# A change to a kernel

A Trainium2 kernel in Tile. Each change is traced through the code before it is run; then its result is given, and at the end why.

## The inputs

From the reference program:

~~~python
D_MODEL = 1024
BATCH = 1
SEQ = 512
DEPTH = 1
D_MIX = D_MODEL
D_CONF = D_MIX // 4
D_ATT = D_MIX // 4
D_SC = D_MIX // 4
D_POOL = D_MIX - D_CONF - D_ATT - D_SC
HEAD_DIM = 64
N_ATT_HEADS = D_ATT // HEAD_DIM
CONF_KERNEL = 31
SC_KERNEL = 3
POOL_WINDOWS = (2, 4, 8, 16)
N_POOL_GROUPS = len(POOL_WINDOWS)
POOL_GROUP_DIM = D_POOL // N_POOL_GROUPS
D_FF = 4 * D_MODEL
D_PLE = 256
Q_BLOCK = 128
EPS = 1e-6
SPLITS = (2 * D_CONF, D_ATT, D_ATT, D_ATT, N_ATT_HEADS, D_SC, D_SC, D_SC, D_POOL)
D_IN = sum(SPLITS)
SPLIT_IDX = tuple(int(s) for s in np.cumsum(SPLITS)[:-1])
HQ_A = 8
HKV_A = 2
DH_A = 64
WINDOW = 128
BLOCK_A = 128
H_B = 4
DK_B = 128
DV_B = 256
GK_RANK = 16
GATE_NORMALIZER = 16.0
CHUNK_B = 64
SUB_B = 16
D_FF_2 = 2816
CONV_W = 3
QA_W = HQ_A * DH_A
KVA_W = HKV_A * DH_A
QKB_W = H_B * DK_B
VB_W = H_B * DV_B
SPLITS_2 = (QA_W, KVA_W, KVA_W, QKB_W, QKB_W, VB_W, VB_W, GK_RANK, D_MODEL, D_MODEL)
_drawn_inputs = setup_inputs
def setup_inputs(seed=0):
    out = dict(first_inputs(seed))
    for name, value in second_inputs(seed + 1).items():
        if name != "x":
            out[name + "_2"] = value
    return out
def setup_inputs(seed=0):
    import zlib
    import numpy as np
    out = dict(_drawn_inputs(seed))
    spreads = {}
    factors = {'b_forget': 8.0,
     'conf_ln_g': 3.285,
     'conf_ln_b': 8.0,
     'pool_scale': 2.877,
     'g_ple_pre': 5.432,
     'ln_mix_g_2': 3.074,
     'q_norm_g_2': 8.0,
     'k_norm_g_2': 8.0,
     'sinks_2': 200.0,
     'b_gk_2': 7.726,
     'gla_norm_g_2': 7.176,
     'ln_ffn_g_2': 2.71,
     'conv_b_2': 8.0}
    for name, (base, spread) in spreads.items():
        noise = np.random.default_rng([zlib.crc32(name.encode()), seed]).standard_normal(out[name].shape)
        drawn = base * np.exp(spread * noise) if base else spread * noise
        out[name] = jnp.asarray(drawn.astype(out[name].dtype))
    for name, factor in factors.items():
        out[name] = (out[name] * factor).astype(out[name].dtype)
    return out
~~~

## The kernel

This version passes the check below. Parts that the changes do not touch are left out, as marked.

~~~python
import itertools
from contextlib import ExitStack
import numpy as np
import concourse.bacc as bacc
import concourse.bass as bass
import concourse.tile as tile
from concourse import mybir
from concourse.bass_utils import run_bass_kernel_spmd
F32 = mybir.dt.float32
F32R = mybir.dt.float32r
BF16 = mybir.dt.bfloat16
U8 = mybir.dt.uint8
# ... lines 13 to 15 left out
AX = mybir.AxisListType
P = 128
S = 512
D = 1024
KT = D // P
NB = S // P
# ... lines 22 to 29 left out
HCUT = (0, 11, 22, 32)
LEVELS = (64, 32, 16, 8, 4, 2, 1)
Z1 = dict(conf_a=0, conf_b=256, q=512, k=768, v=1024, f=1280, sc_h=1284, sc_b=1540, sc_c=1796, pool=2052)
Z2 = dict(qa=0, ka=512, va=640, qb=768, kb=1280, vb=1792, rb=2816, gk=3840, ga=3856, gb=4880)
_PRM = [
    ("g_mix_post", 8), ("g_mlp_pre", 8), ("g_mlp_post", 8), ("g_ple_pre", 8), ("g_ple_post", 8),
    ("g_mix_pre", 8), ("conf_dw", 2 * CONF_KERNEL), ("conf_ln_g", 2), ("conf_ln_b", 2), ("w_sc", 6),
    ("pool_scale", 2), ("b_forget", 4), ("pool_inv", 2), ("pool_cnt", 32),
# ... lines 38 to 48 left out
def weight_plan():
    plan = []
    def chunk(name, blocks, pool=False):
        plan.append((name, blocks, pool))
    def kouter(name, tiles, ks, per=2, pool=0):
        for n, i in enumerate(range(0, len(ks), per)):
            chunk(name, [(k, c) for k in ks[i : i + per] for c in tiles], pool and n % pool == pool - 1)
    def mtile(name, c, ks, per=8, pool=False):
        for i in range(0, len(ks), per):
            chunk(name, [(k, c) for k in ks[i : i + per]], pool)
    k8 = list(range(8))
    z = Z1
# ... lines 61 to 68 stand in the diff
            mtile("w_in", _range(z[n] + t * P), k8, pool=n != "sc_h")
    for t in range(2):
        mtile("w_in", _range(z["pool"] + t * P), k8, pool=t == 0)
    chunk("w_conf_pw", [(k, _range(m * P)) for m in range(2) for k in range(2)])
    kouter("w_out", [_range(m * P) for m in range(4)], [4, 5, 6, 7, 2, 3, 0, 1])
    for m in range(4, 8):
# ... lines 75 to 79 left out
    kouter("w_up", [_range(i * P) for i in range(4)], k8, pool=2)
# ... lines 81 to 86 left out
    kouter("w_ple_gate", [_range(i * P) for i in range(4)], k8, pool=2)
# ... lines 88 to 90 left out
    kouter("w_in_2", [_range(z["qa"] + j * 64, 64) + _range(z["qa"] + (4 + j) * 64, 64) for j in range(4)], k8, pool=2)
    mtile("w_in_2", _range(z["ka"]), k8)
    kouter("w_in_2", [_range(z["gk"], 16) + _range(z["va"]) + _range(z["vb"], 256)], k8)
    def head(h):
# ... lines 95 to 97 left out
        mtile("w_in_2", _range(z["qb"] + h * P), k8)
        mtile("w_in_2", _range(z["kb"] + h * P), k8)
# ... lines 100 to 116 left out
    kouter("w_out_2", [_range(i * P) for i in range(4)], k8)
    for m in range(4, 8):
        mtile("w_out_2", _range(m * P), k8)
    kouter("w_ffn_in_2", [_range(0), _range(D_FF_2), _range(P), _range(D_FF_2 + P)], k8)
# ... lines 121 to 138 left out
        self.bd, self.parts = bd, []
        self.a = None
    def add(self, src, scale=1.0, last=False, eng=None, first=False):
        bd = self.bd
        if self.a is None:
            self.a = bd.sp.tile([P, S], F32, tag="acc", name=bd.name("acc"), bufs=2)
            self.parts.append(self.a)
            if first:
                bd.nc.gpsimd.tensor_tensor(self.a, src, src, ALU.mult)
            else:
                bd.nc.scalar.activation(self.a, src, AF.Square, scale=scale)
            return
        q = bd.sp.tile([P, S], F32, tag="sq", name=bd.name("sq"), bufs=2)
        bd.nc.scalar.activation(q, src, AF.Square, scale=scale)
        if last:
            self.parts.append(q)
        else:
            (eng or bd.nc.vector).tensor_tensor(self.a, self.a, q, ALU.add)
class Builder:
    def __init__(self, tc, A, ctx):
        self.tc, self.nc, self.A, self.ctx = tc, tc.nc, A, ctx
# ... lines 160 to 162 left out
        self.sp = ctx.enter_context(tc.tile_pool(name="sp", bufs=1))
# ... lines 164 to 166 left out
    def name(self, s):
        self.n += 1
        return f"{s}_{self.n}"
    def load_consts(self):
# ... lines 171 to 181 left out
        self.ident, self.ucat, self.bsel = cf[:, 0:128], cf[:, 128:256], cf[:, 256:258]
        self.ones = c.tile([P, P], F32, name="ones")
# ... lines 184 to 188 left out
    def load_more_consts(self):
# ... lines 190 to 192 left out
        self.identb = c.tile([P, P], BF16, name="identb")
        nc.vector.tensor_copy(self.identb, self.ident)
        self.cmask = c.tile([P, P], BF16, name="cmask")
# ... lines 196 to 206 left out
        self.hlg = c.tile([P, 2], F32, name="hlg")
        nc.vector.tensor_scalar(self.hlg, self.p("conf_ln_g"), 0.5, None, ALU.mult)
        self.hlb = c.tile([P, 2], F32, name="hlb")
        nc.vector.tensor_scalar(self.hlb, self.p("conf_ln_b"), 0.5, None, ALU.mult)
# ... lines 211 to 216 left out
    def p(self, n, i=None, w=1):
        o, tot = PRM[n]
        if i is None:
            return self.prm[:, o : o + tot]
        return self.prm[:, o + i : o + i + w]
# ... lines 222 to 229 left out
    def _split(self, i):
# ... lines 231 to 235 left out
        with self.tc.high_priority():
            nc.scalar.activation(hi[:, :cols], raw[:, :cols], AF.Copy)
            eng = nc.gpsimd if PLAN[i][2] else nc.vector
            eng.tensor_tensor(lo[:, :cols], raw[:, :cols], hi[:, :cols].bitcast(F32), ALU.subtract)
        self.spl.append((hi, lo))
    def prefetch(self):
        while len(self.raws) < min(len(PLAN), self.wpos + LOAD_AHEAD):
            self._dma(len(self.raws))
        while len(self.spl) < min(len(PLAN), self.wpos + SPLIT_AHEAD):
            self._split(len(self.spl))
    def nextw(self, ahead=True):
        i = self.wpos
        self.wpos += 1
        if ahead:
            self.prefetch()
        while len(self.raws) <= i:
            self._dma(len(self.raws))
        while len(self.spl) <= i:
            self._split(len(self.spl))
        hi, lo = self.spl[i]
        out, c = [], 0
        for _, cols in PLAN[i][1]:
            out.append((hi[:, c : c + len(cols)], lo[:, c : c + len(cols)]))
            c += len(cols)
        return out
    def spawn(self, delay, gen):
        task = [self.clock + delay, gen]
        self.tasks.append(task)
        return task
    def tick(self, us):
        self.clock += us
        for task in list(self.tasks):
            if task[0] <= self.clock:
                self._step(task)
    def _step(self, task):
        d = next(task[1], None)
        if d is None:
            self.tasks.remove(task)
        else:
            task[0] = self.clock + d
    def finish(self, task):
        while task in self.tasks:
            self._step(task)
    def mm3(self, ps, w, x, first, last, **kw):
        mm = self.nc.tensor.matmul
        (wh, wl), (xh, xl) = w, x
        mm(ps, wl, xh, start=first, stop=False, **kw)
        mm(ps, wh, xh, start=False, stop=False, **kw)
        mm(ps, wh, xl, start=False, stop=last, **kw)
    def mm3_tok(self, ps, x, w, first, last):
        mm = self.nc.tensor.matmul
        (wh, wl), (xh, xl) = w, x
        mm(ps, xh, wl, start=first, stop=False)
        mm(ps, xh, wh, start=False, stop=False)
# ... lines 290 to 296 stand in the diff
        for i in range(0, len(ks), per):
# ... lines 298 to 303 stand in the diff
                        mm(pss[m], w[a * nm + m][0], xh, start=True, stop=False)
                    for m in range(nm):
                        mm(pss[m], w[a * nm + m][1], xh, start=False, stop=False)
                else:
                    for m in range(nm):
                        wh, wl = w[a * nm + m]
                        mm(pss[m], wl, xh, start=False, stop=False)
                        mm(pss[m], wh, xh, start=False, stop=False)
                self.tick(nm * 0.43)
                for m in range(nm):
                    wh, wl = w[a * nm + m]
                    mm(pss[m], wh, xl, start=False, stop=last)
                self.tick(nm * 0.215)
        return pss
    def mtile(self, xs, ks=range(8), per=8, ps=None):
        ps = self.mmps() if ps is None else ps
        ks = list(ks)
        for i in range(0, len(ks), per):
            w = self.nextw()
            for a, k in enumerate(ks[i : i + per]):
                self.mm3(ps, w[a], xs[k], i + a == 0, i + a == len(ks) - 1)
                self.tick(0.645)
        return ps
    def split(self, src, hi, lo, scale=None):
        nc = self.nc
        h32 = hi.bitcast(F32)
        if scale is None:
            nc.scalar.activation(hi, src, AF.Copy)
            nc.vector.tensor_tensor(lo, src, h32, ALU.subtract)
        else:
            nc.scalar.activation(hi, src, AF.Copy if isinstance(scale, float) else AF.Identity, scale=scale)
            nc.vector.scalar_tensor_tensor(lo, src, scale, h32, ALU.mult, ALU.subtract)
    def rsqrt(self, r, src, scale, between=lambda: None):
        V = self.nc.vector
        w = src.shape[1]
        x, t = (self.sp.tile([P, w], F32, tag=f"nr{i}{w}", name=self.name("nr"), bufs=2) for i in "xt")
        V.tensor_scalar(x, src, scale, EPS, ALU.mult, ALU.add)
# ... lines 341 to 348 left out
    def rstd_tok(self, parts, scale, sel=None, n=1, tag="rc", ptag="aux", sqrt=False):
        nc = self.nc
        sel = self.ones[:, :1] if sel is None else sel
        ps = self.aux("st", ptag)
        for i, a in enumerate(parts):
            for b in range(NB):
                self.mm(
                    ps[:, b * n : (b + 1) * n], a[:, b * P : (b + 1) * P], sel, start=(i == 0 and b == 0),
                    stop=(i == len(parts) - 1), skip_group_check=True,
                )
        r = self.sp.tile([P, NB * n], F32, tag=tag, name=self.name(tag), bufs=3)
        if sqrt:
            nc.scalar.activation(r, ps[:, : NB * n], AF.Sqrt, bias=self.eps, scale=scale)
            nc.vector.reciprocal(r, r)
        else:
            self.rsqrt(r, ps[:, : NB * n], scale)
        return r
    def diag(self, r, s):
        V = self.nc.vector
# ... lines 368 to 370 left out
        V.tensor_tensor(rl, r, rh.bitcast(F32), ALU.subtract)
        idb = self.ident.rearrange("p (o k) -> p o k", o=1).to_broadcast([P, n, P])
# ... lines 373 to 378 left out
    def bcast(self, r, ptag="aux"):
        ps = self.aux("bc", ptag)
        self.dgs()
        dg = self.dgh.bitcast(F32)
        idb = self.ident.rearrange("p (o k) -> p o k", o=1).to_broadcast([P, 2, P])
        for i in range(2):
            s = slice(i * 256, i * 256 + 256)
            rb = r[:, 2 * i : 2 * i + 2].rearrange("p (b o) -> p b o", o=1).to_broadcast([P, 2, P])
            self.nc.vector.tensor_tensor(dg[:, s].rearrange("p (b k) -> p b k", b=2), idb, rb, ALU.mult)
            self.mm(ps[:, s], self.ones, dg[:, s], start=True, stop=True)
        return ps
    def bcast_later(self, r, ptag, delay):
        self.dgs()
        self.diag(r, slice(0, S))
        yield delay
        ps = self.aux("bc", ptag)
        self.bcast_mm(ps, slice(0, S))
        return ps
    def dgs(self):
        self.dgh, self.dgl = (self.sp.tile([P, S], F32R, tag="dg" + i, name=self.name("dg"), bufs=1) for i in "hl")
    def to_sb(self, ps):
        R = self.sp.tile([P, S], F32, tag="rst", name=self.name("R"), bufs=1)
        self.nc.scalar.activation(R, ps, AF.Copy)
        return R
    def rchain(self, sq, scale, ptag="aux", sqrt=False):
# ... lines 404 to 409 stand in the diff
        hi = pool.tile([P, S], F32R, tag=tag + "h", name=self.name(tag + "h"), bufs=bufs)
        lo = pool.tile([P, S], F32R, tag=tag + "l", name=self.name(tag + "l"), bufs=bufs)
        return hi, lo
    def psum_phase(self, ctx, name, **tags):
        self.banks, self.cycle = {}, itertools.cycle(["mm"])
        for tag, bufs in tags.items():
            pool = self.tc.tile_pool(name=name + tag, bufs=bufs, space=bass.MemoryType.PSUM, reuse_waits="tile")
            self.banks[tag] = ctx.enter_context(pool)
    def aux(self, what, tag="aux"):
        return self.banks[tag].tile([P, S], F32, tag=tag, name=self.name(what))
    def mmps(self):
        return self.aux("mm", next(self.cycle))
    def post_norm(self, sq, mg, gpost, gpre, spill=None, fill=None):
        nc = self.nc
        sq2 = self.sumsq()
        xs = []
        V, SC = nc.vector, nc.scalar
        E = mybir.EngineType
        with self.tc.manual_schedule(engines={E.DVE, E.Activation, E.PE}):
            fill = fill() if fill else iter(())
            ev = [next(fill, None)]
            r = self.rstd_tok(sq.parts, 1.0 / D, ptag="sw", sqrt=True)
            ev.append(next(fill, None))
            R = self.bcast(r, "sw")
            ev += fill
            for m in range(8):
                if m < len(ev) and ev[m]:
                    ev[m]()
                V.scalar_tensor_tensor(mg[m], mg[m], gpost[:, m : m + 1], R, ALU.mult, ALU.mult)
                V.tensor_tensor(self.h[m], self.h[m], mg[m], ALU.add)
                hi, lo = self.pair(self.xp, "x", 8)
                xs.append((hi, lo))
                SC.activation(hi, self.h[m], AF.Identity, scale=self.p(gpre, m))
# ... lines 443 to 450 left out
    def lo_split(self, m, xs, gpre):
        hi, lo = xs[m]
        self.nc.vector.scalar_tensor_tensor(lo, self.h[m], self.p(gpre, m), hi.bitcast(F32), ALU.mult, ALU.subtract)
    def block1_mixer(self):
        nc, A = self.nc, self.A
        V, SC = nc.vector, nc.scalar
        hip = self.tc.high_priority
        with self.tc.tile_pool(name="m1", bufs=1) as pl, ExitStack() as ctx:
            self.psum_phase(ctx, "ps1", mm=4, lg=2, pt=1, aux=1)
            def t(tag, bufs, shape=None, dt=F32):
                return pl.tile(shape or [P, S], dt, tag=tag, name=self.name(tag), bufs=bufs)
            xs = []
            sq = self.sumsq()
            for k in range(8):
                hi, lo = self.pair(self.xp, "x", 8)
                self.split(self.h[k], hi, lo, self.p("g_mix_pre", k))
# ... lines 467 to 476 stand in the diff
                up = t("pad", 4, [P, S + 32])
                nc.gpsimd.memset(up[:, :30], 0.0)
                with hip():
                    V.tensor_tensor(th, pb, R, ALU.mult)
                    V.tensor_tensor(ga, pa, R, ALU.mult)
                SC.activation(th, th, AF.Tanh, scale=0.5)
                V.scalar_tensor_tensor(up[:, 30 : 30 + S], th, 1.0, ga, ALU.add, ALU.mult)
                conv.append(up)
            self.load_more_consts()
            wpool = t("wpool", 1, [P, 256])
            nc.sync.dma_start(wpool, A["wpool"])
            one256 = t("one256", 1, [P, P])
            V.memset(one256, 1.0 / 256.0)
            w = self.nextw() + self.nextw()
            vtok = t("vtok", 1, [P, NB, 256])
            lf = t("lf", 1, [P, NB, 4])
            for b in range(NB):
                ps = self.mmps()[:, :260]
# ... lines 495 to 558 stand in the diff
                with hip():
                    V.tensor_tensor(cs, pc, R, ALU.mult)
                V.tensor_tensor(cs, cs, R, ALU.mult)
                ph = self.mtile(xs)
                gp = t("pad", 4, [P, S + 32])
                nc.gpsimd.memset(gp[:, :2], 0.0)
                with hip():
                    V.tensor_tensor(gp[:, 2 : 2 + S], cs, ph, ALU.mult)
                pb = self.mtile(xs)
                y, bR = t("s", 4), t("s", 4)
                with hip():
                    V.tensor_tensor(bR, pb, R, ALU.mult)
                V.tensor_scalar(y, gp[:, 0:S], self.p("w_sc", 3 * i), None, ALU.mult)
                for j in (1, 2):
                    V.scalar_tensor_tensor(y, gp[:, j : j + S], self.p("w_sc", 3 * i + j), y, ALU.mult, ALU.add)
# ... lines 574 to 579 stand in the diff
                nc.gpsimd.memset(vp[:, :16], 0.0)
                with hip():
                    V.tensor_tensor(vp[:, 16 : 16 + S], pv, R, ALU.mult)
                s2 = t("pad2", 2, [P, S + 32])
                V.tensor_tensor(s2[:, 2 : 16 + S], vp[:, 2 : 16 + S], vp[:, 1 : 15 + S], ALU.add)
                s4 = t("pad2", 2, [P, S + 32])
                if i == 0:
                    V.tensor_tensor(s4[64:, 16 : 16 + S], s2[64:, 16 : 16 + S], s2[64:, 14 : 14 + S], ALU.add)
                    parts = ((0, s2), (64, s4))
                else:
# ... lines 590 to 594 left out
                    parts = ((0, s8), (64, s16))
                d = t("s", 4)
                hd = t("hd", 2, [P, 16])
                for o, s in parts:
                    V.scalar_tensor_tensor(
                        d[o : o + 64, :], s[o : o + 64, 16 : 16 + S], self.p("pool_inv", i)[o : o + 64],
                        vp[o : o + 64, 16 : 16 + S], ALU.mult, ALU.subtract,
# ... lines 602 to 611 stand in the diff
                u = t("cu", 2)
                V.tensor_scalar(u, up[:, 0:S], self.hconf[:, i * 31 : i * 31 + 1], None, ALU.mult)
# ... lines 614 to 646 stand in the diff
                SC.activation(mg[m], ps, AF.Copy)
# ... lines 648 to 654 stand in the diff
                evac(m, self.mtile(mix))
        return sq, mg
    def block1_mlp(self, sq, mg, spill):
        nc, A = self.nc, self.A
        V, SC = nc.vector, nc.scalar
        hip = self.tc.high_priority
        with self.tc.tile_pool(name="f1", bufs=1, reuse_waits="tile") as pl, ExitStack() as ctx:
            self.cycle = itertools.cycle(["mm"] * 4 + ["gl"] * 2)
            def t(tag, bufs, shape=None, dt=F32):
                return pl.tile(shape or [P, S], dt, tag=tag, name=self.name(tag), bufs=bufs)
            pe = []
            def ple_proj():
                p_ = self.nextw()
                w = self.nextw(False)
                for m in range(4):
                    ps = self.mmps()
                    for k in range(2):
                        self.mm3(ps, w[2 * m + k], p_[k], k == 0, k == 1)
                    e = t("pe", 8)
# ... lines 674 to 680 stand in the diff
                SC.activation(a, a, AF.Square)
                pr = self.pair(pl, "hid", HCUT[1])
                self.split(a, *pr)
                return pr
            hid = {}
            rt = self.spawn(19.0, self.rchain(sq, 1.0 / D, "sw", True))
            pss = self.kouter(4, xs)
            pss.append(self.mtile(xs))
            self.finish(rt)
            R = self.R
            sq = self.sumsq()
            for i, ps in enumerate(pss):
                hid[i] = up_evac(ps)
            for c in range(len(HCUT) - 1):
                ks = range(HCUT[c], HCUT[c + 1])
                for m in ks:
                    if m >= 5:
                        hid[m] = up_evac(self.mtile(xs))
                for m in range(8):
                    ps = self.mtile(hid, ks, 6)
                    if c == 0:
                        SC.activation(mg[m], ps, AF.Copy)
                    else:
                        V.tensor_tensor(mg[m], mg[m], ps, ALU.add)
                    if c == len(HCUT) - 2:
                        sq.add(mg[m], last=(m == 7))
            xs, sq = self.post_norm(sq, mg, self.p("g_mlp_post"), "g_ple_pre", fill=ple_proj)
            rt = self.spawn(19.0, self.rchain(sq, 1.0 / D, "sw", True))
            pss = self.kouter(4, xs)
            pss.append(self.mtile(xs))
            self.finish(rt)
            R = self.R
            sq = self.sumsq()
            def gate_evac(m, ps):
                a = t("s", 3)
                V.tensor_tensor(a, ps, R, ALU.mult)
                SC.activation(a, a, AF.Tanh, scale=0.5)
                V.scalar_tensor_tensor(pe[m], a, 1.0, pe[m], ALU.add, ALU.mult)
                sq.add(pe[m], 0.5, eng=nc.gpsimd)
            for m, ps in enumerate(pss):
                gate_evac(m, ps)
            gate_evac(5, self.mtile(xs))
            st, bc = self.aux("st", "sw"), self.aux("bc", "sw")
            self.dgs()
            r = self.sp.tile([P, NB], F32, tag="rc", name=self.name("rc"), bufs=3)
            parts = sq.parts + [self.sp.tile([P, S], F32, tag="sq", name=self.name("sq"), bufs=2) for _ in range(2)]
            def sums(i, hf):
                for b in (2 * hf, 2 * hf + 1):
                    self.mm(
                        st[:, b : b + 1], parts[i][:, b * P : (b + 1) * P], self.ones[:, :1], start=(i == 0 and b == 0),
                        stop=(i == 2), skip_group_check=True,
                    )
            def first_sums():
                sums(0, 0)
                sums(0, 1)
                yield from ()
# ... lines 737 to 772 left out
            last = [(self.mmps(), t("s", 3)) for m in (6, 7)]
# ... lines 774 to 779 left out
            task = self.spawn(1.3, chain(0))
# ... lines 781 to 795 left out
            def start(k, s):
                for m in range(4):
                    self.mm3(
                        zqp[m][:, s], w[4 * k + m], [x[:, s] for x in xs2[k]], k == 0 and s is ha, False,
                        skip_group_check=True,
# ... lines 801 to 805 left out
            task = self.spawn(0.0, chain(1))
# ... lines 807 to 821 left out
            sq = self.sumsq()
# ... lines 823 to 827 left out
            norm = self.spawn(7.0, self.rchain(sq, 1.0 / D, "gl"))
# ... lines 829 to 835 left out
    def block2_mixer(self, xs, norm, zqp, spill):
        nc, A = self.nc, self.A
        V, SC = nc.vector, nc.scalar
        hp = self.tc.high_priority
        with ExitStack() as ctx:
            pl = ctx.enter_context(self.tc.tile_pool(name="m2", bufs=1, reuse_waits="tile"))
            self.cycle = itertools.cycle(["mm"])
            gctx = ctx.enter_context(ExitStack())
            gl = gctx.enter_context(self.tc.tile_pool(name="m2g", bufs=1, reuse_waits="tile"))
            def t(tag, dt=F32):
                return (pl if tag in "wy" else gl).tile([P, S], dt, tag=tag, name=self.name(tag), bufs=BUFS2[tag])
            def g_(tag, bufs, shape, dt=F32):
                return gl.tile(shape, dt, tag=tag, name=self.name(tag), bufs=bufs)
            def tok_group(dst, n, per):
                pss = [self.mmps()[:, :n] for _ in range(NB)]
# ... lines 851 to 865 left out
            kps = self.mtile(xs, ps=self.aux("mm", "sw"))
            self.finish(norm)
            rc, R = self.rc, self.R
# ... lines 869 to 906 left out
            def log_gates():
# ... lines 908 to 912 left out
                l1 = [t("gt") for _ in range(4)]
# ... lines 914 to 946 left out
            def gla_head(h, q, k, b, vh):
# ... lines 948 to 994 left out
                def transposed():
                    pt = self.aux("kt", "gl")
                    for c in range(NB - 1):
                        nc.tensor.transpose(pt[:, c * P : (c + 1) * P], ke[:, c * P : (c + 1) * P], self.ident)
                    SC.activation(kT[:, :384], pt[:, :384], AF.Copy)
# ... lines 1000 to 1023 left out
                sq = self.sumsq()
                for e in range(2):
                    po = self.aux("po", "gl")
# ... lines 1027 to 1052 left out
            def head_gate(h):
                for e in range(2):
                    ps = self.mtile(xs)
                    z_, th = t("gz"), t("y")
# ... lines 1057 to 1061 left out
            def swa_block(n):
                k0 = 128 if n == 0 else 0
                wd = 256 - k0
                pr = [t("w") for _ in range(4)]
                pts = [t("w") for _ in range(4)]
                for jj in range(2):
                    mx, nm, es, l = (g_(x, 2, [P, 4]) for x in ("mx", "nmx", "es", "l"))
# ... lines 1069 to 1080 left out
                    with hp():
# ... lines 1082 to 1087 left out
                        for j in (2 * jj, 2 * jj + 1):
                            for g in range(2):
                                i = 2 * (j % 2) + g
                                SC.activation(
                                    pr[j][:, g * 256 : g * 256 + wd], lgs[g][:, (j % 2) * 256 : (j % 2) * 256 + wd], AF.Exp,
                                    scale=rqs[:, i : i + 1], bias=nm[:, i : i + 1], accum_out=l[:, i : i + 1],
# ... lines 1094 to 1100 left out
                parts = (1,) if n == 0 else (0, 1)
                for part in parts:
                    for g in range(2):
                        pt = self.aux("pt", "sw")
# ... lines 1105 to 1110 left out
                po = self.aux("po", "sw")
# ... lines 1112 to 1147 left out
            for j in range(4):
                pr = (t("w", F32R), t("w", F32R))
# ... lines 1150 to 1165 left out
            mp = ctx.enter_context(self.tc.tile_pool(name="m2m", bufs=1, reuse_waits="tile"))
            hp2 = self.ctx.enter_context(self.tc.tile_pool(name="hp2", bufs=1, side="right", reuse_waits="tile"))
# ... lines 1168 to 1172 left out
            for i in range(8):
                pr = self.pair(self.xp, "x", 8) if i >= 2 else self.pair(mp, "yb", 2)
# ... lines 1175 to 1177 left out
            for m in range(8):
# ... lines 1179 to 1182 left out
                pr = self.pair(mp, "mr", 8)
                self.split(ga[m], *pr, 0.5)
                mr.append(pr)
            sq = self.sumsq()
            xs2 = []
            def evac(m, ps):
                V.tensor_tensor(self.h[m], self.h[m], ps, ALU.add)
                pr = self.pair(self.xp, "x", 8)
                self.split(self.h[m], *pr, self.p("ln_ffn_g", m))
                xs2.append(pr)
                sq.add(self.h[m], eng=nc.gpsimd)
            for m, ps in enumerate(self.kouter(4, mr)):
# ... lines 1195 to 1197 left out
        return xs2, sq
    def block2_ffn(self, xs, sq):
        nc, A = self.nc, self.A
        V, SC = nc.vector, nc.scalar
        with self.tc.tile_pool(name="f2", bufs=1, reuse_waits="tile") as pl, ExitStack() as ctx:
            self.psum_phase(ctx, "ps4", mm=7, aux=1)
            def t(tag, bufs, shape=None, dt=F32):
                return pl.tile(shape or [P, S], dt, tag=tag, name=self.name(tag), bufs=bufs)
            hid = []
            def evac(i, pa, pu):
                za = t("za", 2, [P, S + 2])
                nc.gpsimd.memset(za[:, :2], 0.0)
                V.tensor_tensor(za[:, 2:], pa, R, ALU.mult)
# ... lines 1211 to 1214 left out
                th = t("th", 2)
                SC.activation(th, c, AF.Tanh, scale=0.5)
                V.scalar_tensor_tensor(c, th, 1.0, c, ALU.add, ALU.mult)
                V.tensor_tensor(th, pu, R, ALU.mult)
                V.tensor_tensor(c, c, th, ALU.mult)
                pr = self.pair(pl, "hid", HT2 // 2 + 1)
                self.split(c, *pr, 0.5)
                hid.append(pr)
            norm = self.spawn(15.0, self.rchain(sq, 1.0 / D))
            pss = self.kouter(4, xs)
            self.finish(norm)
            R = self.R
            evac(0, pss[0], pss[1])
            evac(1, pss[2], pss[3])
            for half in range(2):
                ks = range(HT2 // 2 * half, HT2 // 2 * (half + 1))
                for i in ks:
# ... lines 1232 to 1235 left out
                for m in range(8):
                    ps = self.mtile(hid, ks, 6)
# ... lines 1238 to 1240 left out
BUFS2 = dict(w=16, ya=4, qk=4, b=4, at=2, gt=4, gz=2, y=8)
def build(tc, A):
    nc = tc.nc
    with ExitStack() as ctx:
        bd = Builder(tc, A, ctx)
        dr = ctx.enter_context(tc.tile_pool(name="dr", bufs=1, space=bass.MemoryType.DRAM))
# ... lines 1247 to 1252 stand in the diff
                h = hp.tile([P, S], F32, name=f"h{k}")
                nc.sync.dma_start(h, A["xT"][k])
                bd.h.append(h)
                bd._dma(k)
# ... lines 1257 to 1263 stand in the diff
        xs, sq = bd.block2_mixer(xs, norm, zqp, spill)
        psum.close()
        bd.block2_ffn(xs, sq)
        assert bd.wpos == len(PLAN)
def _layout(i):
    f = np.float32
    g = {k: np.asarray(v) for k, v in i.items()}
    W = {
# ... lines 1272 to 1275 left out
        "p": g["p"][0, 0].T, "w_branch_a_2": g["w_branch_a_2"][0].reshape(2, 4, 64, D).transpose(1, 0, 2, 3).reshape(512, D),
# ... lines 1277 to 1279 left out
    for (name, blocks, _), cols in zip(PLAN, CHUNK_COLS):
# ... lines 1281 to 1293 left out
    for n, w in enumerate(POOL_WINDOWS):
# ... lines 1295 to 1297 left out
    prm = dict(
        g_mix_post=tiles(g["g_mix_post"]), g_mlp_pre=tiles(g["g_mlp_pre"]), g_mlp_post=tiles(g["g_mlp_post"]),
        g_ple_pre=tiles(g["g_ple_pre"]), g_ple_post=tiles(g["g_ple_post"]), g_mix_pre=tiles(g["g_mix_pre"]),
        conf_dw=tiles(g["w_conf_dw"][0]), conf_ln_g=tiles(g["conf_ln_g"]), conf_ln_b=tiles(g["conf_ln_b"]),
        w_sc=tiles(g["w_sc"][0]), pool_scale=tiles(g["pool_scale"]), b_forget=rep(g["b_forget"][0]),
# ... lines 1303 to 1307 left out
    prm = np.concatenate([prm[n] for n, _ in _PRM], 1)
# ... lines 1309 to 1321 left out
    wpool = np.zeros((P, 256), f)
# ... lines 1323 to 1325 left out
    return dict(
        wst=wst, xT=np.ascontiguousarray(g["x"][0].T).reshape(8, P, S), prm=np.ascontiguousarray(prm, f), cf=cf, masks=masks,
        wpool=wpool, wgk=np.ascontiguousarray(g["w_gk_up_2"][0]),
# ... lines 1329 to 1338 left out
~~~

## The check

Each version is built for the chip and then run in the instruction-level simulator with its race detector on. The run must end, and the outputs must be finite and agree with the reference within bounds. A version can fail by a data race, a semaphore race, a deadlock, NaN or inf, wrong values, a read of memory that it has not written, or a refusal by the build. The simulator fills memory that was never written with NaN and refuses most reads of bytes that still belong to an earlier tile. Tile gives a tile its slot at its first write; tiles of one tag take their slots in the order in which the code first writes them, while other ready work may be reordered; a deadlock over slots is found when the kernel is built.

## Change 1, to the kernel above

~~~diff
--- before.py
+++ after.py
@@ -61,8 +61,8 @@
     kouter("w_in", [_range(z["conf_b"]), _range(z["conf_a"]), _range(z["conf_b"] + P), _range(z["conf_a"] + P)], k8, 1)
     for i in range(2):
         chunk("w_in", [(k, _range(z["v"], 260)) for k in range(4 * i, 4 * i + 4)])
-    for n in ("q", "k"):
-        for t in range(2):
+    for t in range(2):
+        for n in ("q", "k"):
             mtile("w_in", _range(z[n] + t * P), k8, pool=t == 0)
     for t in range(2):
         for n in ("sc_c", "sc_h", "sc_b"):
@@ -290,7 +290,7 @@
         mm(ps, xl, wh, start=False, stop=last)
     def mm(self, *a, **k):
         self.nc.tensor.matmul(*a, **k)
-    def kouter(self, nm, xs, ks=range(8), per=2):
+    def kouter(self, nm, xs, ks=range(8), per=2, before={}):
         pss = [self.mmps() for _ in range(nm)]
         ks = list(ks)
         mm = self.nc.tensor.matmul
@@ -298,6 +298,8 @@
             w = self.nextw()
             for a, k in enumerate(ks[i : i + per]):
                 first, last = i + a == 0, i + a == len(ks) - 1
+                for task in before.get(k, ()):
+                    self.finish(task)
                 xh, xl = xs[k]
                 if first:
                     for m in range(nm):
@@ -404,6 +406,10 @@
         self.rc = self.rstd_tok(sq.parts, scale, ptag=ptag, sqrt=sqrt)
         ps = yield from self.bcast_later(self.rc, ptag, 2.4 if sqrt else 3.8)
         self.R = self.to_sb(ps)
+    def wide(self):
+        return self.mgp.tile([P, NB, S], F32, tag="mg", name=self.name("mg"), bufs=2)
+    def mg_tiles(self):
+        return [x[:, i, :] for x in (self.wide(), self.wide()) for i in range(NB)]
     def sumsq(self):
         return SumSq(self)
     def pair(self, pool, tag, bufs):
@@ -467,10 +473,11 @@
                 xs.append((hi, lo))
             for k in range(8):
                 sq.add(self.h[k], first=True, eng=nc.gpsimd)
-            rc = self.rstd_tok(sq.parts, 1.0 / D)
-            R = self.to_sb(self.bcast(rc))
             mix = [None] * 8
+            norm = self.spawn(9.0, self.rchain(sq, 1.0 / D))
             pb0, pa0, pb1, pa1 = self.kouter(4, xs, per=1)
+            self.finish(norm)
+            rc, R = self.rc, self.R
             conv = []
             for i, (pb, pa) in enumerate(((pb0, pa0), (pb1, pa1))):
                 th, ga = t("s", 4), t("s", 4)
@@ -495,64 +502,98 @@
                 for k in range(8):
                     xh, xl = xs[k]
                     self.mm3_tok(ps, (xh[:, b * P : b * P + P], xl[:, b * P : b * P + P]), w[k], k == 0, k == 7)
+                    self.tick(0.33)
                 with hip():
                     SC.activation(vtok[:, b, :], ps[:, :256], AF.Identity, scale=rc[:, b : b + 1])
                     V.scalar_tensor_tensor(
                         lf[:, b, :], ps[:, 256:260], rc[:, b : b + 1], self.p("b_forget", 0, 4), ALU.mult, ALU.add
                     )
-            l1 = t("lf1", 1, [P, NB, 4])
-            SC.activation(l1, lf, AF.Abs)
-            SC.activation(l1, l1, AF.Exp, scale=-1.0)
-            SC.activation(l1, l1, AF.Ln, bias=1.0)
-            lfp = t("lfp", 1, [P, NB, P])
-            nc.gpsimd.memset(lfp, 0.0)
-            V.scalar_tensor_tensor(lfp[:, :, 0:128:32], lf, 0.0, l1, ALU.min, ALU.subtract)
-            psc = self.aux("psc")
-            for b in range(NB):
-                self.mm(psc[:, b * P : (b + 1) * P], lfp[:, b, :], self.ucat, start=(b == 0), stop=False, skip_group_check=True)
-                for b2 in range(b + 1, NB):
-                    self.mm(psc[:, b2 * P : (b2 + 1) * P], lfp[:, b, :], self.ones, start=False, stop=(b2 == NB - 1 and b == NB - 2), skip_group_check=True)
             qh = [t("u", 8, [65, S]) for _ in range(4)]
             kh = [t("u", 8, [65, S]) for _ in range(4)]
             for h in range(4):
                 nc.gpsimd.memset(qh[h][64:65, :], 8.0)
-                SC.activation(kh[h][64:65, :], psc[32 * h : 32 * h + 1, :], AF.Copy, scale=-1.0)
-            for dst in (qh, kh):
-                for i in range(2):
+            lfp = t("lfp", 1, [P, NB, P])
+            nc.gpsimd.memset(lfp, 0.0)
+            def forget():
+                l1 = t("lf1", 1, [P, NB, 4])
+                SC.activation(l1, lf, AF.Abs)
+                SC.activation(l1, l1, AF.Exp, scale=-1.0)
+                SC.activation(l1, l1, AF.Ln, bias=1.0)
+                V.scalar_tensor_tensor(lfp[:, :, 0:128:32], lf, 0.0, l1, ALU.min, ALU.subtract)
+                yield 6.0
+                psc = self.aux("psc")
+                for b in range(NB):
+                    self.mm(psc[:, b * P : (b + 1) * P], lfp[:, b, :], self.ucat, start=(b == 0), stop=False, skip_group_check=True)
+                    for b2 in range(b + 1, NB):
+                        self.mm(
+                            psc[:, b2 * P : (b2 + 1) * P], lfp[:, b, :], self.ones, start=False,
+                            stop=(b2 == NB - 1 and b == NB - 2), skip_group_check=True,
+                        )
+                for h in range(4):
+                    SC.activation(kh[h][64:65, :], psc[32 * h : 32 * h + 1, :], AF.Copy, scale=-1.0)
+                yield 2.0
+            ready = []
+            def attention():
+                yield from forget()
+                items = [(2 * hp + e, qb) for hp in range(2) for qb in range(NB) for e in range(2)]
+                prs, pTs = {}, {}
+                def logits(i):
+                    h, qb = items[i]
+                    n = (qb + 1) * P
+                    lg = self.aux("lg", "lg")
+                    self.mm(lg[:, :n], qh[h][:, qb * P : n], kh[h][:, :n], start=True, stop=False, skip_group_check=True)
+                    self.mm(lg[:, qb * P : n], self.identb, self.cmask, start=False, stop=True, skip_group_check=True)
+                    nm = t("nm", 4, [P, 4])
+                    pr = prs[i] = t("pr", 3)
+                    with hip():
+                        V.tensor_reduce(nm[:, 0:1], lg[:, :n], AX.X, ALU.max)
+                        V.tensor_scalar(nm[:, 1:2], nm[:, 0:1], -0.125, None, ALU.mult)
+                        SC.activation(pr[:, :n], lg[:, :n], AF.Exp, scale=0.125, bias=nm[:, 1:2], accum_out=nm[:, 2:3])
+                        V.reciprocal(nm[:, 3:4], nm[:, 2:3])
+                        V.tensor_scalar(pr[:, :n], pr[:, :n], nm[:, 3:4], None, ALU.mult)
+                def transposed(i):
+                    h, qb = items[i]
+                    n = (qb + 1) * P
+                    if qb == 0:
+                        pTs[h] = self.wide()
+                    pr = prs.pop(i)
+                    pt = self.aux("pt", "pt")
+                    for kb in range(qb + 1):
+                        nc.tensor.transpose(pt[:, kb * P : (kb + 1) * P], pr[:, kb * P : (kb + 1) * P], self.ident)
+                    with hip():
+                        SC.activation(
+                            pTs[h][:, : qb + 1, qb * P : n], pt[:, :n].rearrange("p (k q) -> p k q", k=qb + 1), AF.Copy
+                        )
+                logits(0)
+                logits(1)
+                for i, (h, qb) in enumerate(items):
+                    yield 3.0
+                    transposed(i)
+                    if i + 2 < len(items):
+                        while items[i + 2][0] // 2 >= len(ready):
+                            yield 1.0
+                        logits(i + 2)
+                    if i % 8 == 7:
+                        yield 1.5
+                        po = self.aux("po")
+                        for kb in range(NB):
+                            for e in range(2):
+                                hh = h - 1 + e
+                                self.mm(
+                                    po[64 * e : 64 * e + 64, kb * P :], vtok[:, kb, 64 * hh : 64 * hh + 64],
+                                    pTs[hh][:, kb, kb * P :], start=(kb == 0), stop=(kb == NB - 1), skip_group_check=True,
+                                )
+                        mix[2 + h // 2] = self.pair(self.xp, "x", 8)
+                        self.split(po, *mix[2 + h // 2])
+            att = self.spawn(0.0, attention())
+            self.tick(0.0)
+            for i in range(2):
+                for dst in (qh, kh):
                     ps = self.mtile(xs)
                     with hip():
                         V.tensor_tensor(dst[2 * i][:64, :], ps[:64, :], R[:64, :], ALU.mult)
                         V.tensor_tensor(dst[2 * i + 1][:64, :], ps[64:, :], R[64:, :], ALU.mult)
-            for hp in range(2):
-                po = self.aux("po")
-                for h in (2 * hp, 2 * hp + 1):
-                    pT = t("pT", 1, [P, NB, S])
-                    for qb in range(NB):
-                        n = (qb + 1) * P
-                        lg = self.aux("lg", "lg")
-                        self.mm(lg[:, :n], qh[h][:, qb * P : n], kh[h][:, :n], start=True, stop=False, skip_group_check=True)
-                        self.mm(lg[:, qb * P : n], self.identb, self.cmask, start=False, stop=True, skip_group_check=True)
-                        nm = t("nm", 4, [P, 4])
-                        V.tensor_reduce(nm[:, 0:1], lg[:, :n], AX.X, ALU.max)
-                        V.tensor_scalar(nm[:, 1:2], nm[:, 0:1], -0.125, None, ALU.mult)
-                        pr = t("pr", 3)
-                        SC.activation(pr[:, :n], lg[:, :n], AF.Exp, scale=0.125, bias=nm[:, 1:2], accum_out=nm[:, 2:3])
-                        V.reciprocal(nm[:, 3:4], nm[:, 2:3])
-                        V.tensor_scalar(pr[:, :n], pr[:, :n], nm[:, 3:4], None, ALU.mult)
-                        pt = self.aux("pt", "pt")
-                        for kb in range(qb + 1):
-                            nc.tensor.transpose(pt[:, kb * P : (kb + 1) * P], pr[:, kb * P : (kb + 1) * P], self.ident)
-                        SC.activation(
-                            pT[:, : qb + 1, qb * P : n], pt[:, :n].rearrange("p (k q) -> p k q", k=qb + 1), AF.Copy
-                        )
-                    o = 64 * (h % 2)
-                    for kb in range(NB):
-                        self.mm(
-                            po[o : o + 64, kb * P :], vtok[:, kb, 64 * h : 64 * h + 64], pT[:, kb, kb * P :],
-                            start=(kb == 0), stop=(kb == NB - 1), skip_group_check=True,
-                        )
-                mix[2 + hp] = self.pair(self.xp, "x", 8)
-                self.split(po, *mix[2 + hp])
+                ready.append(i)
             for i in range(2):
                 pc = self.mtile(xs)
                 cs = t("s", 4)
@@ -574,6 +615,7 @@
                 V.tensor_tensor(y, y, bR, ALU.mult)
                 mix[4 + i] = self.pair(pl, "mix", 4)
                 self.split(y, *mix[4 + i])
+            pooled = []
             for i in range(2):
                 pv = self.mtile(xs)
                 vp = t("pad", 4, [P, S + 32])
@@ -602,10 +644,13 @@
                     )
                     V.tensor_tensor(hd[o : o + 64, :], s[o : o + 64, 16:32], self.p("pool_cnt", 16 * i, 16)[o : o + 64], ALU.mult)
                     V.tensor_tensor(d[o : o + 64, :16], hd[o : o + 64, :], vp[o : o + 64, 16:32], ALU.subtract)
-                ps = self.mmps()
-                self.mm(ps, wpool[:, i * P : (i + 1) * P], d, start=True, stop=True)
-                mix[6 + i] = self.pair(pl, "mix", 4)
-                self.split(ps, *mix[6 + i], self.p("pool_scale", i))
+                def pool_out(i, d):
+                    ps = self.aux("pl")
+                    self.mm(ps, wpool[:, i * P : (i + 1) * P], d, start=True, stop=True)
+                    mix[6 + i] = self.pair(pl, "mix", 4)
+                    self.split(ps, *mix[6 + i], self.p("pool_scale", i))
+                    yield from ()
+                pooled.append(self.spawn(8.0, pool_out(i, d)))
             us = []
             for i in range(2):
                 up = conv[i]
@@ -614,33 +659,40 @@
                 for j in range(1, CONF_KERNEL):
                     V.scalar_tensor_tensor(u, up[:, j : j + S], self.hconf[:, i * 31 + j : i * 31 + j + 1], u, ALU.mult, ALU.add)
                 us.append(u)
-            pm = self.aux("pm", "lg")
-            for i in range(2):
-                self.mm(pm, one256, us[i], start=(i == 0), stop=(i == 1))
-            sq = self.sumsq()
-            for i in range(2):
-                V.tensor_tensor(us[i], us[i], pm, ALU.subtract)
-                sq.add(us[i], last=(i == 1))
-            Rc = self.bcast(self.rstd_tok(sq.parts, 1.0 / 256, ptag="lg"), "lg")
-            ys = []
-            for i in range(2):
-                u = us[i]
-                V.tensor_tensor(u, u, Rc, ALU.mult)
-                th = t("s", 4)
-                SC.activation(th, u, AF.Tanh, scale=self.hlg[:, i : i + 1], bias=self.hlb[:, i : i + 1])
-                V.tensor_scalar(u, u, self.p("conf_ln_g", i), self.p("conf_ln_b", i), ALU.mult, ALU.add)
-                V.scalar_tensor_tensor(th, th, 1.0, u, ALU.add, ALU.mult)
-                pr = (t("u", 8, dt=F32R), t("u", 8, dt=F32R))
-                self.split(th, *pr, 0.5)
-                ys.append(pr)
-            w = self.nextw()
-            for m in range(2):
-                ps = self.aux("pw", "lg")
-                for k in range(2):
-                    self.mm3(ps, w[2 * m + k], ys[k], k == 0, k == 1)
-                mix[m] = self.pair(self.xp, "x", 8)
-                self.split(ps, *mix[m])
-            mg = [self.mgp.tile([P, S], F32, tag="mg", name=self.name("mg"), bufs=8) for _ in range(8)]
+            def conformer():
+                pm = self.aux("pm", "lg")
+                for i in range(2):
+                    self.mm(pm, one256, us[i], start=(i == 0), stop=(i == 1))
+                sq = self.sumsq()
+                with hip():
+                    for i in range(2):
+                        V.tensor_tensor(us[i], us[i], pm, ALU.subtract)
+                        sq.add(us[i])
+                yield 4.0
+                with hip():
+                    r = self.rstd_tok(sq.parts, 1.0 / 256, ptag="lg")
+                    Rc = yield from self.bcast_later(r, "lg", 3.8)
+                    ys = []
+                    for i in range(2):
+                        u = us[i]
+                        V.tensor_tensor(u, u, Rc, ALU.mult)
+                        th = t("s", 4)
+                        SC.activation(th, u, AF.Tanh, scale=self.hlg[:, i : i + 1], bias=self.hlb[:, i : i + 1])
+                        V.tensor_scalar(u, u, self.p("conf_ln_g", i), self.p("conf_ln_b", i), ALU.mult, ALU.add)
+                        V.scalar_tensor_tensor(th, th, 1.0, u, ALU.add, ALU.mult)
+                        pr = (t("u", 8, dt=F32R), t("u", 8, dt=F32R))
+                        self.split(th, *pr, 0.5)
+                        ys.append(pr)
+                yield 5.0
+                w = wpw
+                for m in range(2):
+                    ps = self.aux("pw", "lg")
+                    for k in range(2):
+                        self.mm3(ps, w[2 * m + k], ys[k], k == 0, k == 1)
+                    mix[m] = self.pair(self.xp, "x", 8)
+                    self.split(ps, *mix[m])
+            conf = self.spawn(0.0, conformer())
+            mg = self.mg_tiles()
             sq = self.sumsq()
             def evac(m, ps):
                 sq.add(ps, last=(m == 7))
@@ -648,7 +700,8 @@
                 if m == 4:
                     w = self.sp.tile([P, 1], F32, name="warm1")
                     SC.activation(w, mg[m][:, :1], AF.Sqrt, bias=self.eps, scale=0.0)
-            pss = self.kouter(4, mix, [4, 5, 6, 7, 2, 3, 0, 1])
+            wpw = self.nextw()
+            pss = self.kouter(4, mix, [4, 5, 6, 7, 2, 3, 0, 1], before={6: pooled, 2: [att], 0: [conf]})
             for m in range(4):
                 evac(m, pss[m])
             for m in range(4, 8):
@@ -674,7 +727,7 @@
                     pe.append(e)
                     yield lambda e=e, ps=ps: SC.activation(e, ps, AF.Copy)
             xs, sq = self.post_norm(sq, mg, self.p("g_mix_post"), "g_mlp_pre", fill=ple_proj)
-            mg = [self.mgp.tile([P, S], F32, tag="mg", name=self.name("mg"), bufs=8) for _ in range(8)]
+            mg = self.mg_tiles()
             def up_evac(ps):
                 a = t("s", 3)
                 V.scalar_tensor_tensor(a, ps, 0.0, R, ALU.max, ALU.mult)
@@ -1247,6 +1300,7 @@
         spill = [dr.tile([P, S], F32, name=f"spill{m}") for m in range(8)]
         bd.xp = ctx.enter_context(tc.tile_pool(name="xp", bufs=1))
         bd.load_consts()
+        ctx.enter_context(tc.manual_schedule(engines={mybir.EngineType.PE}))
         with tc.tile_pool(name="hp", bufs=1) as hp, tc.tile_pool(name="mgp", bufs=1) as bd.mgp:
             bd.h = []
             for k in range(8):
@@ -1257,7 +1311,6 @@
                 if k == 3:
                     nc.sync.dma_start(bd.cf, A["cf"])
             sq, mg = bd.block1_mixer()
-            ctx.enter_context(tc.manual_schedule(engines={mybir.EngineType.PE}))
             psum = ctx.enter_context(ExitStack())
             bd.psum_phase(psum, "ps2", mm=4, gl=2, sw=2)
             xs, norm, zqp = bd.block1_mlp(sq, mg, spill)
~~~

### Trace

**Step 1. The hunks in order.**
- Plan: weight chunks for q and k go from q0,q1,k0,k1 to q0,k0,q1,k1.
- `kouter` gains `before`, which finishes tasks ahead of a given k.
- `wide()` and `mg_tiles()`: tag `mg` goes from 8 × [P,512] to 2 × [P,4,512].
- Norm: `rstd_tok` and `bcast` become a spawned `rchain` on `aux`.
- Forget gate and attention become a generator `attention()`. It touches `qh`/`kh` (tag `u`, 8 slots), `lg`, `pt`, `aux`, `pr`, `nm`, `mg` and `mix[2..3]`.
- Pool output becomes a task on `aux`, no longer `mm`.
- The conformer becomes a task on `lg`; its weights come from `wpw`.
- `block1_mlp` takes its accumulators from `mg_tiles()`.
- PE `manual_schedule` now begins before `block1_mixer`.

**Step 2. Does the plan match consumption?** The code runs `for i in range(2): for dst in (qh, kh): ps = self.mtile(xs)`, so q0,k0,q1,k1. The plan now emits t outside and n inside, the same order. Then sc_c,sc_h,sc_b twice, pool twice, `w_conf_pw`, `w_out`. `wpw = self.nextw()` stands just before the `kouter` that consumes `w_out`. The order agrees.

**Step 3. Tag `mg`.** 2 × 4 × 512 × 4 B = 16 KiB, equal to 8 × 2 KiB. First writes: head 0 at item 0, head 1 at item 1, heads 2 and 3 at items 8 and 9, then the accumulators in `evac`. Heads 0 and 1 are last read by `po` at item 7, emitted before item 8. `mg_tiles()` may be called earlier, but a slot is taken at first write, and `evac` follows `before={... 2: [att] ...}`. This closes.

**Step 4. The norm task.** `self.spawn(9.0, self.rchain(sq, 1.0 / D))` uses `st` then `bc` on the one `aux` bank; `st` is read out by `rsqrt` before `bc` is written. `self.finish(norm)` precedes `rc, R = self.rc, self.R`. Every use of `R` and `rc` comes later. No fault.

**Step 5. The attention clock, by hand.** Let the clock be 0 at `att = self.spawn(0.0, attention())`. `self.tick(0.0)` meets `task[0] <= self.clock` and steps the generator: `l1`, `lfp`, then `yield 6.0`, so the task is due at 6.0.
- q0: `mtile` ticks 0.645 after each of 8 k, ending at 5.16. Its evacuation writes `qh[0][:64]` and `qh[1][:64]`.
- k0: ticks at 5.805, then 6.45. At 6.45 (k=1) the task steps: `psc` matmuls, the copies into `kh[h][64:65, :]`, then `yield 2.0`, due at 8.45.
- Ticks 7.095, 7.74 and 8.385 pass. At 9.03 (k=5 of k0) the task steps again. `yield from forget()` returns and the next statements are `logits(0)` and `logits(1)`.

**Step 6. What does `logits(0)` read there?** `items[0]` is (0, 0), n = 128. It issues `self.mm(lg[:, :n], qh[h][:, qb * P : n], kh[h][:, :n], ...)`, which reads all 65 partitions of `kh[0][:, :128]`. `logits(1)` reads `kh[1]` likewise.

Who has written partitions 0 to 63 of `kh[0]`? Only `V.tensor_tensor(dst[2 * i][:64, :], ps[:64, :], R[:64, :], ALU.mult)` with `dst` = `kh`, i = 0. It stands after `ps = self.mtile(xs)` returns, at 10.32. At 9.03 that call still has k=6 and k=7 to go. Only row 64 has been written.

Is there a guard? `while items[i + 2][0] // 2 >= len(ready)` stands before `logits(i + 2)`, so it covers items 2 onward. `ready.append(i)` for i=0 also runs only after k0. Nothing stands before `logits(0)` and `logits(1)`.

Could the scheduler put the read later? The read precedes the write in program order, so the tracked edge is write-after-read: the evacuation is held behind these matmuls. PE is also held to program order. The inverted order is fixed.

**Step 7. Are these bytes some other tile's?** Tag `u` has 8 slots, and the eight `qh`/`kh` tiles are its first users in pool `m1`. Rows 0 to 63 of `kh[0]` were never written under that name. The simulator's fill there is NaN. If the read is let through, `lg`, the max, `pr`, `pTs[0]`, `po` and `mix[2]` carry NaN onward. The fault is met at the matmul itself, for items 0 and 1; items 2 to 15 are issued after the matching keys.

**Step 8. Could the build deadlock earlier over `aux`?** `mix[2 + h // 2] = self.pair(self.xp, "x", 8)` needs the slots of `xs[0]`, which PE last reads in pool mtile 1. `po` for heads 0,1 sits in the one `aux` bank until then. Any later `aux` matmul ahead of that mtile would close a cycle under PE order.

Times: items 0 and 1 step at 12.255 and 15.48, then every 3.225; item 7 at 34.83, `po` at 36.765; item 8 at 39.99, item 15 at about 62.565. Before pool mtile 1 stand 4 + 6 + 1 = 11 mtiles, or 56.76, and it ends at 61.92. The second `po` comes beyond that. `pool_out` is due 8.0 after its spawn, so at 64.76 at the earliest, inside `kouter`. No cycle here, though the margin for the second `po` is small.

**Step 9. The conformer and `wpw`.** Spawned at delay 0.0, it first steps at a tick inside `kouter`, after `wpw` is bound. `lg` then serves `pm`, `st`, `bc` and two `pw`; the last attention logits (item 15) are emitted at item 13, about 56.1, so both banks are free. Its final part runs when k=0 is reached, so `wpw` is held over three `w_out` chunks that PE uses first. This is safe only if the split pool has slots enough beside the one that `wpw` holds; those lines are left out, so it stays open. `before={6: pooled, 2: [att], 0: [conf]}` finishes each producer before `xh, xl = xs[k]` reads its `mix` entry; k=4 and 5 come from `mix[4 + i]`, already written.

**Step 10. Operands.** `pool_out(i, d)` receives `i` and `d` by argument, so rebinding does no harm. `pTs[h]` is written by ScalarE from PSUM into SBUF. The GpSimd memsets touch SBUF only, respecting the Trainium skill's PSUM rule that GpSimd cannot reach PSUM. Nothing illegal appears.

**Step 11. Weighing.** The unguarded `logits(0)` and `logits(1)` are certain on every schedule: emitted at 9.03, against keys written after 10.32. The `wpw` hold is only possible. The forecast is a failure by reading never-written rows of `kh[0]` and `kh[1]`; NaN in the outputs would be the same fault seen further down.

Verdict before the run: it reads memory that it has not written, or goes out of bounds (chance of passing: 6 in 100).

### Result

The version read memory that it had not written, or went out of bounds.

~~~text
RuntimeError: Attempt to read data for sbuf tensor u_57_552 (id: 115) accessed memory that's partially uninitialized
~~~

## Trying a fix

Steps 5 to 7 found this fault. The partially uninitialized `u_57_552` carries the tag `u` of `qh` and `kh`. `logits(0)` and `logits(1)` read rows 0 to 63 of `kh[0]` and `kh[1]` before the first k evacuation writes them. A repair must hold both calls until `ready` has an entry.

~~~diff
--- before.py
+++ after.py
@@ -565,4 +565,6 @@
                             pTs[h][:, : qb + 1, qb * P : n], pt[:, :n].rearrange("p (k q) -> p k q", k=qb + 1), AF.Copy
                         )
+                while not ready:
+                    yield 1.0
                 logits(0)
                 logits(1)
~~~

`ready.append(0)` follows the evacuations of q0 and k0, so both first calls then read written rows; they move from 9.03 to about 11.61. The first `po` comes near 39.3, and item 15 and the second `po` fall inside `kouter`, after the last mtile that reads `xs` and before k=2. The last logits still precede the conformer on `lg`. What remains is the slot count behind the held `wpw`, which is not printed, and any fault that the first one hid. Chance of passing: 84 in 100.

The patched version passed the check.

The run confirms the forecast: the held `logits(0)` and `logits(1)` pass, and no hidden fault showed in the check; the patched version was not run on a chip. The patch cures the fault. It issues `logits(0)` and `logits(1)` in the second tick after the first key `mtile`, and the items behind them move later with them; the place given up, inside that key `mtile`, was never a legal one for these reads. No other place needs the guard, since `while items[i + 2][0] // 2 >= len(ready)` covers the later items.

## Why change 1 failed

The deciding rule, from the code and the message: a reader that stands before the writer in program order is not made to wait for it. Tile's tracking puts the write behind the read, so the order has to be right when the generator issues the matmul. In the earlier kernel, attention stood after the whole `qh`/`kh` loop, and that protected these reads. A chip would multiply whatever those rows held, so it would be harmed (not run).

The trace in hindsight. The trace's verdict was right, and for the right cause. Steps 5, 6 and 7 decided it, and the ticks of step 5 hold when recounted.

One number in step 8 is off: the 0.645 ticks end at 61.92 and the next tick is the 1.72 of `kouter`, so item 15 steps at 63.64, not 62.565. The step's conclusion stands. The trace did not look at the `yield from` inside the conformer's `with hip():`; the patched version keeps it and passes the check.

Step 9 rested on left-out lines for the split pool's slots. The patched version keeps `wpw` held across the same `kouter`, and its pass settles that doubt for the build and simulator only. The `aux` bank of step 8 raised no deadlock in the patched version, although there the second `po` comes later still, at 68.8.

To carry over. When straight-line work becomes a generator stepped by a clock, work out the tick at which its first reads are issued and check that the code has issued the write of every element they read by then; a guard inside the loop does not cover items issued before it.
